# A change to a kernel

A Trainium2 kernel in Tile. Each change is traced through the code before it is run; then its result is given, and at the end why.

## The inputs

From the reference program:

~~~python
D_MODEL = 1024
BATCH = 1
SEQ = 512
DEPTH = 2
DEC_BATCH = 8
DEC_SEQ = 16
PAST_LEN = 256
CHUNK = 64
N_PREV_CHUNKS = 8
WINDOW = N_PREV_CHUNKS * CHUNK
BAND = (N_PREV_CHUNKS + 1) * CHUNK
N_HEADS = 8
HEAD_DIM = 64
ATTN_W = N_HEADS * HEAD_DIM
CONV_W = 512
CONV_K = 3
REL_CLIP = 128
N_REL = 2 * REL_CLIP + 1
D_FF = 2816
EPS = 1e-6
NEG_INF = -1e30
IN_COLS = 3 * CONV_W + 3 * ATTN_W + 2 * D_MODEL
kernel_name = "hybrid_shortconv_chunkband_macaron_step"
_drawn_inputs = setup_inputs
def setup_inputs(seed: int = 0) -> dict:
    key = jax.random.key(seed)
    ks = jax.random.split(key, 24)
    f32 = jnp.float32
    kv_rows = min(WINDOW, PAST_LEN)
    def nrm(k, shape, scale):
        return jax.random.normal(k, shape, f32) * scale
    def gain(k, shape):
        return 1.0 + 0.02 * jax.random.normal(k, shape, f32)
    return {
        "x_prompt": nrm(ks[0], (BATCH, SEQ, D_MODEL), 1.0),
        "x_sample": nrm(ks[1], (DEC_BATCH, DEC_SEQ, D_MODEL), 1.0),
        "cache_k": nrm(ks[2], (DEPTH, DEC_BATCH, kv_rows, N_HEADS, HEAD_DIM), 1.0),
        "cache_v": nrm(ks[3], (DEPTH, DEC_BATCH, kv_rows, N_HEADS, HEAD_DIM), 1.0),
        "state_conv": nrm(ks[4], (DEPTH, DEC_BATCH, CONV_K - 1, CONV_W), 1.0),
        "norm_ffn1": gain(ks[5], (DEPTH, D_MODEL)),
        "w_ffn1_gu": nrm(ks[6], (DEPTH, D_MODEL, 2 * D_FF), D_MODEL ** -0.5),
        "w_ffn1_down": nrm(ks[7], (DEPTH, D_FF, D_MODEL), D_FF ** -0.5),
        "norm_mix": gain(ks[8], (DEPTH, D_MODEL)),
        "w_in": nrm(ks[9], (DEPTH, D_MODEL, IN_COLS), D_MODEL ** -0.5),
        "b_gate": nrm(ks[10], (DEPTH, 2 * D_MODEL), 0.02),
        "w_conv": nrm(ks[11], (DEPTH, CONV_K, CONV_W), CONV_K ** -0.5),
        "rel_bias": nrm(ks[12], (DEPTH, N_HEADS, N_REL), 0.1),
        "w_conv_out": nrm(ks[13], (DEPTH, CONV_W, D_MODEL), CONV_W ** -0.5),
        "w_attn_out": nrm(ks[14], (DEPTH, ATTN_W, D_MODEL), ATTN_W ** -0.5),
        "w_o": nrm(ks[15], (DEPTH, D_MODEL, D_MODEL), D_MODEL ** -0.5),
        "norm_ffn2": gain(ks[16], (DEPTH, D_MODEL)),
        "w_ffn2_gu": nrm(ks[17], (DEPTH, D_MODEL, 2 * D_FF), D_MODEL ** -0.5),
        "w_ffn2_down": nrm(ks[18], (DEPTH, D_FF, D_MODEL), D_FF ** -0.5),
        "norm_final": gain(ks[19], (D_MODEL,)),
    }
def setup_inputs(seed=0):
    import zlib
    import numpy as np
    out = dict(_drawn_inputs(seed))
    spreads = {}
    factors = {'norm_ffn1': 3.304,
     'b_gate': 29.241,
     'rel_bias': 20.466,
     'norm_ffn2': 5.412,
     'norm_final': 8.049}
    for name, (base, spread) in spreads.items():
        noise = np.random.default_rng([zlib.crc32(name.encode()), seed]).standard_normal(out[name].shape)
        drawn = base * np.exp(spread * noise) if base else spread * noise
        out[name] = __import__('jax').numpy.asarray(drawn.astype(out[name].dtype))
    for name, factor in factors.items():
        out[name] = (out[name] * factor).astype(out[name].dtype)
    return out
~~~

## The kernel

This version passes the check below. Parts that the changes do not touch are left out, as marked.

~~~python
from contextlib import ExitStack
import numpy as np
import concourse.bass as bass
import concourse.tile as tile
from concourse import mybir
from concourse._compat import with_exitstack
from concourse.masks import make_identity
F32 = mybir.dt.float32
F32R = mybir.dt.float32r
AF = mybir.ActivationFunctionType
ALU = mybir.AluOpType
PSUM = bass.MemoryType.PSUM
P = 128
D = 1024
L = 2
SEQ = 512
NB = 8
TS = 16
T = SEQ + NB * TS
HT = T // 2
PAST = 256
H = 8
HD = 64
AW = H * HD
CW = 512
FF = 2816
KT = D // P
FT = FF // P
FH = FT // 2
CT = CW // P
CHUNK = 64
CLIP = 128
CH = 1024
EPS = 1e-6
NEG = -1e30
USEG = 2 + TS
NP = KT // 2
NT = T // P
FFNS = {"a0": ((4, 4, 4, 4, 4, 2), 4), "b0": ((2, 4, 4, 4, 8), 0),
        "a1": ((4, 4, 4, 4, 4, 2), 0), "b1": ((3, 4, 4, 4, 4, 3), 0)}
PARTS = slice(0, 3 * P), slice(3 * P, T)
TURNS = (
    ("r0d1", "g3e1", "g3e2", "g3e2", "g3e2"), ("g0e3", "g1e2", "g1e3", "g1e3", "g1e3"),
    ("g2e3", "g2e4", "g2e7", "g2e7", "g2e7"), ("g0e3", "g0e4", "g0e7", "g0e7", "g0e7"),
)
ROWS = (1, 2)
XT4, XN6, XT7, X21, X22, X11, XT5 = range(7)
UW = 2 + SEQ + NB * USEG
O_G1, O_GM, O_G2, O_GF = 0, L * KT, 2 * L * KT, 3 * L * KT
O_BG = O_GF + KT
O_WC = O_BG + L * 2 * KT
O_ST = O_WC + L * 3 * CT
NSM = O_ST + L * CT * NB * 2
def chunk_at(name, j):
    at = 0
    for n in FFNS[name][0]:
        if j < at + n:
            return at, n
        at += n
def by_seven(name, j):
    at, n = chunk_at(name, j)
    return n == 4 and at >= FFNS[name][1] and at + n < FT
def ffn_order(name):
    chunks, plain = FFNS[name]
    out, held, j0 = [], [], 0
    for n in chunks:
        ms = list(range(KT)) if held else []
        step = max(2, -(-KT // n))
        for j in range(j0, j0 + n):
            out.append(("std" if j < plain else "gu", j))
            if ms and by_seven(name, held[0]):
                for _ in range((ROWS if n > 2 else (1, 1)).count(j - j0)):
                    out.append(("rows", (ms[:4], held)))
                    ms = ms[4:]
            elif ms:
                out.append(("down", [(m, held) for m in ms[:step]]))
                ms = ms[step:]
        held = list(range(j0, j0 + n))
        j0 += n
    return out + [("cut", None)] + [("down", [(m, held)]) for m in range(KT)]
def mixer_order():
    mix = lambda *rows: ("mix", rows)
    out = [("v", None)] + [mix(("q", p), ("k", p)) for p in range(AW // P)]
    for c in range(0, CT, 2):
        out += [mix(("C", c + i), ("V", c + i)) for i in range(2)] + [mix(("B", c), ("B", c + 1))]
    gates = [mix(("g", m), ("g", m + 1)) for m in range(0, 2 * KT, 2)]
    out += gates[:2] + [("co", m) for m in range(4)]
    for i, g in enumerate(gates[2:]):
        name, m = ("co", 4 + 2 * i) if i < 2 else ("ao", 2 * i - 4)
        out += [g, (name, m), (name, m + 1)]
    return out + [("o", m) for m in range(KT)]
def kinds():
    out = []
    def plain(n):
        out.extend([8] * (n // 8) + [n % 8] * (n % 8 > 0))
    def ffn(name):
        held = 0
        for what, a in ffn_order(name):
            if what == "gu":
                plain(held)
                held = 0
                out.append("gu")
            elif what == "std":
                held += 2 * KT
            elif what == "cut":
                plain(held)
                held = 0
            elif what == "rows":
                plain(held)
                held = 0
                out.append("gu")
            else:
                held += sum(len(js) for _, js in a)
        plain(held)
    for l in range(L):
        ffn(f"a{l}")
        held = 0
        for what, _ in mixer_order():
            if what == "mix":
                plain(held)
                held = 0
                out.append("mix")
            else:
                held += {"v": KT * AW // P, "o": KT}.get(what, CT)
        plain(held)
        ffn(f"b{l}")
    return out
def two(ps):
    return ps[:, :, :HT]
def halves(t):
    return t.rearrange("p (a b) -> p a b", a=2)
@with_exitstack
def trunk(ctx: ExitStack, tc: tile.TileContext, xin, wst, small, pbias, samplebias, kcache, vcache,
          yout, ko, vo, co):
    nc = tc.nc
    PE, DVE, ACT, POOL, SP = nc.tensor, nc.vector, nc.scalar, nc.gpsimd, nc.sync
    cp = ctx.enter_context(tc.tile_pool(name="cp", bufs=1))
    xp = ctx.enter_context(tc.tile_pool(name="xp", bufs=1))
    hp = ctx.enter_context(tc.tile_pool(name="hp", bufs=KT))
    wp = ctx.enter_context(tc.tile_pool(name="wp", bufs=3))
    tp = ctx.enter_context(tc.tile_pool(name="tp", bufs=4))
    sp = ctx.enter_context(tc.tile_pool(name="sp", bufs=2))
    ps = ExitStack()
    banks = {}
    def layout(name, pairs):
        ps.close()
        banks.clear()
        for tag, n in (("acc", 2 * pairs), ("pr", 4 - 4 * pairs), ("att", 4)):
            if n:
                banks[tag] = ps.enter_context(
                    tc.tile_pool(name=f"{tag}{name}", bufs=n, space=PSUM, reuse_waits="tile"))
    ORDERED = {mybir.EngineType.PE, mybir.EngineType.DVE, mybir.EngineType.Activation}
    def acc(name):
        return banks["acc"].tile([P, 2, 512], F32, tag="acc", name=name)
    def att(name):
        return banks["att"].tile([P, 512], F32, tag="att", name=name)
    def pr(name):
        return banks["pr"].tile([P, 512], F32, tag="pr", name=name)
    def tmp(name):
        return tp.tile([P, UW], F32, tag="t", name=name)[:, :T]
    def split(hi, lo, src):
        ACT.copy(hi, src)
        DVE.tensor_tensor(out=lo, in0=src, in1=hi.bitcast(F32), op=ALU.subtract)
    slabs, n = [], 0
    for kind in kinds():
        if kind in ("gu", "mix"):
            slabs += [(kind, n, i) for i in range(4)]
            n += 2
        else:
            slabs.append(("plain", n, kind * P))
            n += 1
    assert n == wst.shape[0]
    raws, ready = [], []
    sums, pool, spool = {}, [None], [None]
    def load(i):
        while len(raws) <= i:
            n = len(raws)
            raw = wp.tile([P, CH], F32, tag="raw", name=f"raw{n}", bufs=3)
            raws.append(raw)
            SP.dma_start(raw, wst[n])
        return raws[i]
    def add(out, a, b):
        DVE.tensor_tensor(out=out, in0=a, in1=b, op=ALU.add)
    h1, h2 = slice(0, CH // 2), slice(CH // 2, CH)
    whole = slice(0, CH)
    sources = {}
    def source(i):
        if i >= len(slabs):
            return None
        if i not in sources:
            kind, n, arg = slabs[i]
            ra = load(n)
            if kind == "plain":
                sources[i] = [(ra, slice(0, arg))]
            elif arg == 0:
                sources[i] = [(ra, whole)]
            else:
                rb = load(n + 1)
                if arg == 1 and kind == "gu":
                    st = sums[n] = pool[0].tile([P, CH], F32, tag="s65", name=f"s65_{n}", bufs=1)
                    add(st[:, h2], rb[:, h1], rb[:, h2])
                    add(st[:, h1], st[:, h2], ra[:, h1])
                    sources[i] = [(st, whole)]
                elif arg == 1:
                    flush()
                    st = sums[n] = spool[0].tile([P, CH // 2], F32, tag="s6", name=f"s6_{n}", bufs=1)
                    add(ra[:, h1], ra[:, h1], rb[:, h1])
                    add(st, ra[:, h1], rb[:, h2])
                    add(rb[:, h1], rb[:, h1], rb[:, h2])
                    sources[i] = [(st, h1), (rb, h1)]
                elif arg == 2:
                    if kind == "gu":
                        add(ra[:, h1], ra[:, h1], rb[:, h1])
                    add(ra[:, h2], sums.pop(n)[:, h1], ra[:, h2])
                    sources[i] = [(ra, whole)]
                else:
                    sources[i] = [(rb, h2)]
        return sources[i]
    pending = []
    def prep(i):
        if i < len(ready) or i >= len(slabs):
            return
        assert i == len(ready)
        parts = source(i)
        hi = wp.tile([P, CH], F32R, tag="whi", name=f"whi{i}", bufs=3)
        lo = wp.tile([P, CH], F32R, tag="wlo", name=f"wlo{i}", bufs=3)
        ready.append((hi, lo))
        o = 0
        for src, c in parts:
            d = slice(o, o + c.stop - c.start)
            o = d.stop
            ACT.copy(hi[:, d], src[:, c])
            pending.append((lo[:, d], src[:, c], hi[:, d]))
    def flush():
        for lo, src, hi in pending:
            DVE.tensor_tensor(out=lo, in0=src, in1=hi.bitcast(F32), op=ALU.subtract)
        pending.clear()
    used = [0]
    def slab(hold=False):
        flush()
        i = used[0]
        used[0] += 1
        while len(ready) < min(i + 2, len(slabs)):
            prep(len(ready))
            flush()
        prep(i + 2)
        if not hold:
            flush()
        return ready[i], slabs[i]
    def ahead():
        source(len(ready))
    def begin():
        prep(used[0] + 2)
    def quiet():
        used[0] += 1
        return ready[used[0] - 1]
    def chunk():
        return slab()[0]
    hold = [False]
    class Tiles:
        def __init__(self):
            self.cur = None
            self.at = self.n = 0
        def take(self):
            if self.at == self.n:
                self.cur, (kind, _, width) = slab(hold[0])
                assert kind == "plain"
                self.at, self.n = 0, width // P
            j = self.at
            self.at += 1
            return tuple(c[:, j * P : (j + 1) * P] for c in self.cur)
    tiles = Tiles()
    def soon():
        return tc.high_priority(offset=300)
    def multiply(ps, ws, xs, first, last):
        (wh, wl), (xh, xl) = ws, xs
        for j, (w, x) in enumerate(((wh, xh), (wh, xl), (wl, xh))):
            for a in range(2):
                PE.matmul(ps[:, a, :HT], w, x[:, a * HT : (a + 1) * HT],
                          start=first and j == 0, stop=last and j == 2)
    def steps(ps, ops, at=()):
        n = len(ops)
        for k, (xh, xl) in enumerate(ops):
            if k in at:
                at[k]()
            multiply(ps, tiles.take(), (xh, xl), k == 0, k == n - 1)
            yield
    def product(ps, ops, at=()):
        for _ in steps(ps, ops, at):
            pass
    def block(ps, s, half, ops, ks, start, stop):
        for kp in ks:
            w = [z[:, (half * NP + kp) * P : (half * NP + kp + 1) * P] for z in s]
            xh, xl = ops(kp)
            for j, (a, b) in enumerate(((w[0], xh), (w[0], xl), (w[1], xh))):
                PE.matmul(ps, a, b, start=start and kp == 0 and j == 0,
                          stop=stop and kp == NP - 1 and j == 2, skip_group_check=True)
    sm = cp.tile([P, NSM], F32, name="sm")
    ACT.dma_start(sm, small)
    ident = cp.tile([P, P], F32, name="ident")
    make_identity(nc, ident)
    ones = cp.tile([P, P], F32, name="ones")
    POOL.memset(ones, 1.0)
    epst = cp.tile([P, 1], F32, name="epst")
    POOL.memset(epst, EPS)
    early = cp.tile([P, 1], F32, name="early")
    less = cp.tile([P, L * KT], F32, name="less")
    POOL.tensor_scalar(out=less, in0=sm[:, O_GM : O_GM + L * KT], scalar1=-1.0, scalar2=None, op0=ALU.mult)
    x = [xp.tile([P, T], F32, name=f"x{k}") for k in range(KT)]
    for k in range(KT):
        SP.dma_start(x[k], xin[:, k, :])
        if k == 0:
            raws.append(wp.tile([P, CH], F32, tag="raw", name="raw0", bufs=3))
# ... lines 314 to 316 left out
    def norm(name, goff, ssum):
        out = []
        for k in range(KT):
            g = sm[:, goff + k : goff + k + 1]
            hi = hp.tile([P, T], F32R, tag="hhi", name=f"hhi{name}_{k}")
            lo = hp.tile([P, T], F32R, tag="hlo", name=f"hlo{name}_{k}")
# ... lines 323 to 334 left out
        st.caps = sp.tile([P, T], F32, tag="rr", name=f"caps{name}", bufs=2)
        st.rr = sp.tile([P, T], F32, tag="rr", name=f"rr{name}", bufs=2)
        def sums():
            st.sums([ssum], st.bank)
            st.roots()
            st.turn(ssum, st.r)
        def spread():
            for a in range(2):
                c = slice(a * HT, (a + 1) * HT)
                ps = pr(f"nbc{name}_{a}")[:, :HT]
                PE.matmul(ps, ones, ssum[:, c], start=True, stop=True)
                ACT.copy(st.rr[:, c], ps)
        return out, st, (sums, spread)
    class Stats:
        def __init__(self, name):
            self.name = name
            self.s = sp.tile([P, NT], F32, tag="nrms", name=f"nrms{name}", bufs=3)
            self.r = sp.tile([P, NT], F32, tag="ninv", name=f"ninv{name}", bufs=2)
        def sums(self, parts, ps):
            self.ps = ps
            for c in range(NT):
                for i, z in enumerate(parts):
                    PE.matmul(ps[:, c : c + 1], z[:, c * P : (c + 1) * P], ones[:, 0:1],
                              start=i == 0, stop=i == len(parts) - 1)
        def roots(self):
            ACT.activation(self.s, self.ps[:, :NT], AF.Sqrt, bias=epst[:, 0:1], scale=1.0 / D)
            DVE.reciprocal(self.r, self.s)
        def turn(self, out, r):
            n = out.shape[1] // P
            DVE.tensor_tensor(out=out.rearrange("p (c t) -> p c t", c=n),
                              in0=ident.unsqueeze(1).to_broadcast([P, n, P]),
                              in1=r.unsqueeze(2).to_broadcast([P, n, P]), op=ALU.mult)
    def scaled(out, ps, rr):
        DVE.tensor_tensor(out=halves(out), in0=two(ps), in1=halves(rr), op=ALU.mult)
    class Expand(Stats):
        def __init__(self, fp, name, goff, prev):
            super().__init__(name)
            self.fp, self.goff, self.prev = fp, goff, prev
            self.ssum = fp.tile([P, T], F32, tag="ssum", name=f"ssum{name}", bufs=1)
            self.rho = fp.tile([P, T], F32, tag="rho", name=f"rho{name}", bufs=1)
            self.ops, self.late = [], []
            self.sq = self.rest = self.rr = None
            self.known = False
        def final(self, m, square=True):
            kp, odd = divmod(m, 2)
            n = f"{self.name}_{kp}"
            if not odd:
                self.E = self.fp.tile([P, 3, HT], F32, name=f"xe{n}", tag="even", bufs=1)
                hi = self.fp.tile([P, 7, HT], F32R, name=f"xhi{n}", tag=f"xhi{kp}")
                lo = self.fp.tile([P, 7, HT], F32R, name=f"xlo{n}", tag=f"xlo{kp}")
                self.ops.append((hi, lo))
            else:
                O = self.fp.tile([P, 5, HT], F32, name=f"xo{n}", tag="odd", bufs=1)
            E = self.E
# ... lines 389 to 393 left out
            B = O[:, 3:5] if odd else E[:, 0:3:2]
# ... lines 395 to 413 left out
                def rest():
                    ACT.copy(hi[:, 0:3], O[:, 0:3])
                    self.late.append((lo[:, 0:3], O[:, 0:3], hi[:, 0:3]))
                    if end:
                        self.flush()
# ... lines 419 to 425 left out
        def flush(self):
            for lo, src, hi in self.late:
                DVE.tensor_tensor(out=lo, in0=src, in1=hi.bitcast(F32), op=ALU.subtract)
            self.late.clear()
        def weights(self, m):
            if m == KT - 3:
                source(used[0] + 3)
            elif m == KT - 1:
                self.flush()
                ahead()
                flush()
                begin()
        def square(self, m):
            if m == 0:
                ACT.activation(self.ssum, x[0], AF.Square)
            else:
                self.sq = tmp(f"sq{self.name}_{m}")
                ACT.activation(self.sq, x[m], AF.Square)
        def add(self):
            if self.sq is not None:
                add(self.ssum, self.ssum, self.sq)
            self.sq = None
        def total(self, ps):
            self.sums([self.ssum], ps)
        def root(self):
            ACT.activation(self.s, self.ps[:, :NT], AF.Sqrt, bias=epst[:, 0:1], scale=1.0 / D)
        def diagonal(self):
            DVE.reciprocal(self.r, self.s)
            if self.prev is not None:
                DVE.tensor_tensor(out=self.r, in0=self.r, in1=self.prev.s, op=ALU.mult)
            self.turn(self.ssum, self.r)
        def spread(self, ps):
            for a in range(2):
                c = slice(a * HT, (a + 1) * HT)
                PE.matmul(ps[a], ones, self.ssum[:, c], start=True, stop=True)
            for a in range(2):
                ACT.copy(self.rho[:, a * HT : (a + 1) * HT], ps[a])
            ACT.activation(early, epst, AF.Silu)
            self.known = True
        def inverse(self):
            self.rr = sp.tile([P, T], F32, tag="rr", name=f"rr{self.name}", bufs=2)
            DVE.tensor_tensor(out=self.rr, in0=self.rho, in1=self.prev.rr, op=ALU.mult)
    def opening(fp, name, goff, n, put, tails):
# ... lines 469 to 471 left out
        whi, wlo = (wp.tile([P, CH], F32R, tag=f"w{t}", name=f"w{t}0", bufs=3) for t in ("hi", "lo"))
        ready.append((whi, wlo))
        for k in range(KT):
            g = sm[:, goff + k : goff + k + 1]
            hi = hp.tile([P, T], F32R, tag="hhi", name=f"hhi{name}_{k}")
            lo = hp.tile([P, T], F32R, tag="hlo", name=f"hlo{name}_{k}")
# ... lines 478 to 490 left out
        def out(i):
# ... lines 492 to 500 left out
            u = tmp(f"u{name}_{j}") if j > 1 else sp.tile([P, T], F32, tag="rr", name=f"u{name}_{j}", bufs=2)
# ... lines 502 to 507 left out
        def begun():
            ex.total(att(f"nps{name}"))
            ex.root()
            ex.diagonal()
        at = {2: {4: begun}, 3: {1: lambda: ex.spread([att(f"nbc{name}_{a}")[:, :HT] for a in range(2)])}}
# ... lines 513 to 542 left out
        def parts(j, u):
            hi = hp.tile([P, T], F32R, tag="hhi", name=f"ahi{name}_{j}")
            lo = hp.tile([P, T], F32R, tag="hlo", name=f"alo{name}_{j}")
            split(hi, lo, u)
            put(j, (hi, lo))
# ... lines 548 to 552 left out
        def new(i):
            return bank(f"m{i}{n}")[:, :HT]
        def mul(ps, s, half, x, start):
            for ks in (range(NP // 2), range(NP // 2, NP)):
                block(ps, s, half, x, ks, start, True)
                yield
        def weights():
            with tc.high_priority(offset=150):
                return chunk()
# ... lines 562 to 588 left out
    def gate_up(fp, n, ex, first, turned, tails, put, j, pair, later, at):
        pa, pb, pc = (att(f"p{i}{n}")[:, :HT] for i in "abc")
        def cap(name):
            return fp.tile([P, 2, HT], F32, tag="cap", name=f"{name}{n}", bufs=5)
        def mul(ps, s, half, x, ks, start, stop):
            block(ps, s, half, lambda kp: tuple(z[:, x] for z in ex.ops[kp]), ks, start, stop)
        def spot(name):
            step(later, f"g{at}{name}")
# ... lines 597 to 633 left out
            def third():
                mul(pc, s2, 1, X22, every, False, True)
                add(u[:, t2], pc, u2)
# ... lines 637 to 690 left out
        def tail(weights=True):
# ... lines 692 to 694 left out
            hi = hp.tile([P, T], F32R, tag="hhi", name=f"ahi{n}")
            lo = hp.tile([P, T], F32R, tag="hlo", name=f"alo{n}")
# ... lines 697 to 708 left out
    class Pair:
        def __init__(self, fp, name, i, later, spots):
            self.fp, self.name, self.i, self.later, self.spots = fp, name, i, later, spots
            self.E, self.X, self.done = None, {}, 0
        def product(self, n, u, g, hi, lo):
            if self.E is None:
                z = self.E = self.fp.tile([P, 3, HT], F32, name=f"de{n}", tag="even", bufs=1)
# ... lines 716 to 718 left out
            else:
                z = self.O = self.fp.tile([P, 5, HT], F32, name=f"do{n}", tag="odd", bufs=1)
# ... lines 721 to 728 left out
        def low(self, lo, hi, z):
            DVE.tensor_tensor(out=lo, in0=z, in1=hi.bitcast(F32), op=ALU.subtract)
        def keep(self, kinds, hi, lo):
            for i, kind in enumerate(kinds):
                c = slice(i * HT, (i + 1) * HT)
                self.X[kind] = hi[:, c], lo[:, c]
        def rest(self):
            E, O = self.E, self.O
# ... lines 737 to 741 left out
            hi, lo = (hp.tile([P, T], F32R, tag=f"h{i}", name=f"t{i}{self.name}") for i in ("hi", "lo"))
# ... lines 743 to 747 left out
            hi, lo = (self.fp.tile([P, HT], F32R, tag=f"t4{i}{self.i}", name=f"t4{i}{self.name}", bufs=1)
# ... lines 749 to 754 left out
    def step(later, place):
        for p in later:
            while p.done < 5 and p.spots[p.done] == place:
                next(p.work)
                p.done += 1
    def down_rows(fp, n, ms, pairs, tails, later):
        A, B = (acc(f"d{i}{n}") for i in "ab")
# ... lines 762 to 765 left out
        def mul(ps, s, half, kind, start):
            for u in range(2):
                for i, pair in enumerate(pairs):
                    kp = half * NP + 2 * u + i
                    wh, wl = (z[:, kp * P : (kp + 1) * P] for z in s)
                    xh, xl = pair.X[kind]
                    for j, (w, y) in enumerate(((wh, xh), (wh, xl), (wl, xh))):
                        PE.matmul(ps[u], w, y, start=start and i == 0 and j == 0,
                                  stop=i == 1 and j == 2, skip_group_check=True)
        def place(name):
            step(later, f"r{int(second)}{name}")
        def tail():
            for t in tails:
                t(False)
            tails.clear()
        def stage(name, ps, scale=0.5):
            z = fp.tile([P, 2, HT], F32, tag="cap", name=f"{name}{n}", bufs=5)
            if ps is A:
                ACT.activation(z, two(A), AF.Copy, scale=scale)
            else:
                for u in range(2):
                    ACT.activation(z[:, u], ps[u], AF.Copy, scale=scale)
            return z
        def send(z, r, cols):
            for u in range(2):
                POOL.dma_start(x[ms[2 * u + r]][:, cols], z[:, u], accum_op=ALU.add)
        def take(ps, r, cols, scale=0.5):
            for u in range(2):
                xs = x[ms[2 * u + r]][:, cols]
                DVE.scalar_tensor_tensor(out=xs, in0=ps[u], scalar=scale, in1=xs, op0=ALU.mult, op1=ALU.add)
# ... lines 796 to 832 left out
    def ffn(name, fp, ex, goff, after, end=False):
        act, tails, later, pairs = {}, [], [], {}
        first_two = FFNS[name][0][-1] == 4
        nxt = None
        chunks, plain = FFNS[name]
        last = FT - chunks[-1]
        hold[0] = True
        mode = ExitStack()
        free = min(j for j in range(FT) if by_seven(name, j)) + 2
        def order(engines):
            mode.close()
            mode.enter_context(tc.manual_schedule(engines=engines))
# ... lines 845 to 908 left out
    def mixer(l, after):
        with tc.tile_pool(name=f"yp{l}", bufs=1, reuse_waits="tile") as yp, \
             tc.tile_pool(name=f"op{l}", bufs=1, reuse_waits="tile") as op:
            yas = yp.tile([P, CT, T], F32, name=f"ya{l}")
            h, st, stats = norm(f"m{l}", O_GM + l * KT, yas[:, 0, :])
            rr = st.rr
            ycp = [yp.tile([P, 2, T], F32, name=f"yc{l}_{c}") for c in range(CT // 2)]
# ... lines 916 to 919 left out
            cs = st.caps[:, t1], st.caps[:, t2], op.tile([P, HT], F32, name=f"c5{l}")
            gates = {}
            def sigmoid(g, m, scale=1.0):
                bg = O_BG + l * 2 * KT + m
                ACT.activation(g, g, AF.Sigmoid, bias=sm[:, bg : bg + 1], scale=scale)
            layout(f"a{l}", 0)
            with tc.tile_pool(name=f"mp{l}", bufs=2, reuse_waits="tile") as mp:
                cn = mp.tile([P, CT, 2 * (1 + NB)], F32, name=f"cn{l}", bufs=1)
                rr2 = mp.tile([P, T], F32, name=f"rr2{l}", bufs=1)
                def pair(n, *given):
                    return seven(f"{l}_{n}", pr, ops.X, *cs, *given)
                def upper(u):
                    return lambda pb: add(u[:, t1], pb, cs[0]), lambda pc: add(u[:, t2], pc, cs[1])
                def lower(g, scale=-1.0):
                    def by(c, src):
                        DVE.scalar_tensor_tensor(out=g[:, c], in0=src, scalar=scale, in1=rr[:, c],
                                                 op0=ALU.mult, op1=ALU.mult)
                    def second(pa):
                        add(g[:, t2], pa, cs[2])
                        by(t2, g[:, t2])
                    return second, lambda pa: by(t1, pa)
                def both(n, u, g, third, last, scale=-1.0):
                    (up1, up2), (lo2, lo1) = upper(u), lower(g, scale)
                    def end1(pc):
                        up2(pc)
                        third()
                    def end2(pa):
                        lo1(pa)
                        last()
                    return pair(n, up1, lo2, end1, end2)
                def gate_pair(m):
                    u, g = gates[m], gates[m + 1] = tmp(f"g{l}_{m}"), tmp(f"g{l}_{m + 1}")
                    def third():
                        DVE.tensor_tensor(out=u, in0=u, in1=rr, op=ALU.mult)
                        sigmoid(u, m)
                    return both(f"g{m}", u, g, third, lambda: sigmoid(g, m + 1))
# ... lines 956 to 961 left out
                        def third():
                            DVE.tensor_tensor(out=u, in0=u, in1=rr, op=ALU.mult)
                            DVE.tensor_tensor(out=ycs[c], in0=ycs[c], in1=u, op=ALU.mult)
                        def last():
                            DVE.tensor_tensor(out=ycs[c + 1], in0=ycs[c + 1], in1=g, op=ALU.mult)
# ... lines 967 to 972 left out
            with tc.tile_pool(name=f"gp{l}", bufs=1, reuse_waits="tile") as gp, \
# ... lines 974 to 988 left out
    class Operands:
        def __init__(self, l, pool, h, first, second):
            self.l, self.h = l, h
            self.ts = [tuple(pool.tile([P, 3, HT], F32R, name=f"t{i}{l}_{kp}") for i in ("hi", "lo"))
                       for kp in range(NP)]
            self.a = [halves(z) for z in first]
            self.b = [halves(second[kp % len(second)]) for kp in range(NP)]
            t1, t2 = slice(0, HT), slice(HT, T)
            of_h = lambda odd, c: lambda kp: tuple(z[:, c] for z in h[2 * kp + odd])
            made = lambda i: lambda kp: tuple(z[:, i] for z in self.ts[kp])
            self.X = {"11": of_h(0, t1), "T5": of_h(0, t2), "21": of_h(1, t1), "22": of_h(1, t2),
                      "N6": made(0), "T7": made(1), "T4": made(2)}
        def gains(self, kp):
            e, o = (O_GM + self.l * KT + k for k in (2 * kp, 2 * kp + 1))
            return sm[:, e : e + 1], sm[:, o : o + 1], less[:, o - O_GM : o - O_GM + 1]
        def minus(self, out, a, s, b):
            DVE.scalar_tensor_tensor(out=out, in0=a, scalar=s, in1=b, op0=ALU.mult, op1=ALU.subtract)
        def parts(self, hi, lo, z):
            ACT.copy(hi, z)
            DVE.tensor_tensor(out=lo, in0=z, in1=hi.bitcast(F32), op=ALU.subtract)
        def early(self, kp):
            a, b = self.a[kp], self.b[kp]
            ge, _, no = self.gains(kp)
            ACT.activation(b[:, 1], x[2 * kp][:, HT:], AF.Copy, scale=ge)
            self.minus(a[:, 1], x[2 * kp][:, :HT], ge, b[:, 1])
            self.minus(a[:, 0], x[2 * kp + 1][:, HT:], no, a[:, 1])
            self.parts(*(z[:, 0] for z in self.ts[kp]), a[:, 0])
        def late(self, kp):
            a, b = self.a[kp], self.b[kp]
            _, go, no = self.gains(kp)
            self.minus(b[:, 0], x[2 * kp + 1][:, HT:], go, b[:, 1])
            self.minus(b[:, 1], x[2 * kp + 1][:, :HT], no, a[:, 0])
            self.parts(*(z[:, 1:3] for z in self.ts[kp]), b)
        def t5(self, kp):
            self.parts(*(z[:, HT:] for z in self.h[2 * kp]), self.a[kp][:, 1])
    def outputs(l, gp, X, st, cs, ycs, yas, sigmoid, gates):
        rr, t1, t2 = st.rr, slice(0, HT), slice(HT, T)
        spare = [gp.tile([P, 2, T], F32, name=f"mm{l}_{i}") for i in range(2)]
# ... lines 1027 to 1064 left out
        def parts(pool, tag, name, src):
            hi, lo = (pool.tile([P, T], F32R, tag=f"{tag}{i}", name=f"{name}{i}") for i in ("hi", "lo"))
            split(hi, lo, src)
            return hi, lo
        def out(m, y, then=None):
            py = acc(f"py{l}_{m}")
            product(py, y)
            if then:
                then()
            g = gates[m]
            if m < KT:
                DVE.tensor_tensor(out=halves(mm[m]), in0=two(py), in1=halves(g), op=ALU.mult)
            else:
                DVE.tensor_tensor(out=halves(g), in0=two(py), in1=halves(g), op=ALU.mult)
                add(mm[m - KT], mm[m - KT], g)
            flush()
        yc, ya, mo = [], [], []
        def take(y, name, srcs):
            for c, src in enumerate(srcs):
                y.append(parts(gp, f"y{c}", f"{name}{l}_{c}", src))
        def give(ms):
            for m in ms:
                mo.append(parts(hp, "h", f"m{l}_{m}", mm[m]))
# ... lines 1088 to 1098 left out
    def attention(l, h, norms, stats, ops, mp, yas, ycp, both, others):
# ... lines 1100 to 1102 left out
        NQ = SEQ // P
        KS = PAST + TS
        bd = mp.tile([P, NB, npair, 2 * TS], F32, name=f"bd{l}", bufs=1)
        POOL.memset(bd, 0.0)
        ks = mp.tile([P, npair, NB * TS], F32, name=f"ks{l}", bufs=1)
        qa, ka = {}, {}
        def qk(p):
            q = qa[p] = mp.tile([P, T], F32, name=f"q{l}_{p}", tag="q")
            k = ka[p] = mp.tile([P, T], F32, name=f"k{l}_{p}", tag="k")
            def queries():
                DVE.scalar_tensor_tensor(out=q, in0=q, scalar=HD ** -0.5, in1=rr, op0=ALU.mult, op1=ALU.mult)
                for e in range(2):
                    r = slice(e * HD, (e + 1) * HD)
                    POOL.tensor_copy(bd[r, :, p, e * TS : (e + 1) * TS],
                                     q[r, SEQ:].rearrange("p (b t) -> p b t", b=NB))
            def keys():
                POOL.dma_start(ko[l, :, p, :], k)
                POOL.tensor_copy(ks[:, p, :], k[:, SEQ:])
            return both(f"qk{p}", q, k, queries, keys)
        def work():
            for p in range(1, npair):
                yield from qk(p)
            yield from others
        def fill(n):
            for _ in range(n):
                next(stream, None)
# ... lines 1129 to 1143 left out
        vs = [mp.tile([P, AW], F32, name=f"v{l}_{t}", bufs=1) for t in range(nt)]
# ... lines 1145 to 1158 left out
        def scores(p):
            heads = [2 * p + e for e in range(2)]
            bias, ss, st = [], [], []
            for hh in heads:
                n = f"{l}_{hh}"
                bias.append(mp.tile([P, SEQ], F32, name=f"bias{n}", tag="bias"))
                POOL.dma_start(bias[-1], pbias[l, hh])
                POOL.memset(bias[-1][0:CHUNK, SEQ - CHUNK :], NEG)
                ss.append(mp.tile([P, offs[-1] + SEQ], F32, name=f"s{n}", tag="s") if p % 2
                          else ycp[hh % 2].rearrange("p a t -> p (a t)"))
                st.append(mp.tile([P, 4, NQ], F32, name=f"st{n}", tag="st", bufs=4))
# ... lines 1170 to 1190 left out
        def weigh(hh, s, st):
            parts = [(offs[i], (i + 1) * P) for i in range(NQ)]
            softmax(s, st, parts)
            for i, (o, w) in enumerate(parts):
                ACT.activation(s[:, o : o + w], s[:, o : o + w], AF.Copy, scale=st[:, 3, i : i + 1])
            weights[hh] = s
        def values(p):
            pt = [mp.tile([P, offs[-1] + SEQ], F32, name=f"pt{l}_{2 * p + e}", tag="pt") for e in range(2)]
            at = [sum(P * (NQ - i) for i in range(j)) for j in range(NQ)]
            def turn(j, e):
                w = (NQ - j) * P
                s = weights[2 * p + e]
                ptp = att(f"ptp{l}_{2 * p + e}_{j}")[:, :w]
                for i in range(j, NQ):
                    PE.transpose(ptp[:, (i - j) * P : (i - j + 1) * P],
                                 s[:, offs[i] + j * P : offs[i] + (j + 1) * P], ident)
                with soon():
                    (ACT.copy if e else DVE.tensor_copy)(pt[e][:, at[j] : at[j] + w], ptp)
# ... lines 1209 to 1235 left out
        sbias = mp.tile([P, KS], F32, name=f"sbias{l}", bufs=1)
        POOL.dma_start(sbias, samplebias[l])
        G = 4
        held, ptx = {}, [None]
        def sscores(b):
            n = f"{l}_{b}"
            kcs = []
            for e, tag in enumerate("qk"):
                kc = mp.tile([P, T], F32, name=f"kc{n}_{e}", tag=tag)
                kcs.append(kc[:, : npair // 2 * KS].rearrange("p (a k) -> p a k", k=KS))
                SP.dma_start(kcs[e][:, :, :PAST], kcache[l, b, :, e * npair // 2 : (e + 1) * npair // 2])
            vraw = mp.tile([P, offs[-1] + SEQ], F32, name=f"vc{n}", tag="s")
# ... lines 1248 to 1250 left out
            vn = mp.tile([P, SEQ], F32, name=f"vn{n}", tag="bias")[:TS, :AW]
# ... lines 1252 to 1258 left out
            box = mp.tile([P, offs[-1] + SEQ], F32, name=f"ss{n}", tag="pt")
            s = box[:, :KS]
            st = mp.tile([P, 4, NQ], F32, name=f"sst{n}", tag="st", bufs=4)
# ... lines 1262 to 1312 left out
    def softmax(s, st, parts):
        n = len(parts)
        with soon():
            DVE.tensor_scalar(out=st[:, 1, :n], in0=st[:, 0, :n], scalar1=-1.0, scalar2=None, op0=ALU.mult)
        for i, (o, w) in enumerate(parts):
            ACT.activation(s[:, o : o + w], s[:, o : o + w], AF.Exp, bias=st[:, 1, i : i + 1],
                           accum_out=st[:, 2, i : i + 1])
        with soon():
            DVE.reciprocal(st[:, 3, :n], st[:, 2, :n])
    def conv(l, c, pair, upper, c5, rr2, cn, y):
# ... lines 1323 to 1325 left out
        u = tp.tile([P, UW], F32, name=f"u{n}", tag="t")
# ... lines 1327 to 1329 left out
        def minus(out, a, b):
            DVE.scalar_tensor_tensor(out=out, in0=a, scalar=-1.0, in1=b, op0=ALU.mult, op1=ALU.mult)
        def third(pc):
            half(pc)
            DVE.tensor_tensor(out=ct, in0=ct, in1=rr2, op=ALU.mult)
            minus(u[:, 2 + HT : 2 + SEQ], y[:, HT:SEQ], ct[:, HT:SEQ])
            minus(us[:, :, 2:], samp(y), samp(ct))
# ... lines 1337 to 1351 left out
    class Final:
        def __init__(self):
            self.st = Stats("f")
            self.ssum = [pool[0].tile([P, c.stop - c.start], F32, tag=t, name=f"fsum{a}", bufs=1)
                         for a, (c, t) in enumerate(zip(PARTS, ("ssum", "rho")))]
        def all(self, ops):
            ws = [[tiles.take() for _ in ops] for m in range(KT)]
            flush()
            rr = sp.tile([P, PARTS[0].stop], F32, tag="rr", name="frr", bufs=2)
            A, B = PARTS
# ... lines 1362 to 1396 left out
        def product(self, a, m, ops, ws):
            n = PARTS[a].stop - PARTS[a].start
            self.pd = att(f"pdf{a}_{m}")[:, :n]
            for k, ((xh, xl), (wh, wl)) in enumerate(zip(ops, ws)):
                for j, (w, z) in enumerate(((wh, xh), (wh, xl), (wl, xh))):
                    PE.matmul(self.pd, w, z[:, PARTS[a]], start=k == 0 and j == 0,
                              stop=k == len(ops) - 1 and j == 2)
        def take(self, a, m, added):
            xm = x[m][:, PARTS[a]]
            DVE.scalar_tensor_tensor(out=xm, in0=self.pd, scalar=0.5, in1=xm, op0=ALU.mult, op1=ALU.add)
            self.sq = self.ssum[a] if m == 0 else tmp(f"sqf{a}_{m}")[:, : xm.shape[1]]
            ACT.activation(self.sq, xm, AF.Square)
            if m and added:
                add(self.ssum[a], self.ssum[a], self.sq)
        def add(self, z, start=False, stop=False):
            for b in range(2):
                PE.matmul(self.ps[:, b : b + 1], z[:, b * P : (b + 1) * P], ones[:, 0:1],
                          start=start, stop=stop)
        def root(self, a):
            cs = slice(PARTS[a].start // P, PARTS[a].stop // P)
            ACT.activation(self.st.s[:, cs], self.ps, AF.Sqrt,
                           bias=epst[:, 0:1], scale=1.0 / D)
        def turn(self, a):
            cs = slice(PARTS[a].start // P, PARTS[a].stop // P)
            DVE.reciprocal(self.st.r[:, cs], self.st.s[:, cs])
            self.st.turn(self.ssum[a], self.st.r[:, cs])
        def spread(self, a):
            ps = att(f"nbcf{a}")[:, : PARTS[a].stop - PARTS[a].start]
            PE.matmul(ps, ones, self.ssum[a], start=True, stop=True)
            return ps
        def out(self, k, c, rr):
            DVE.scalar_tensor_tensor(out=x[k][:, c], in0=x[k][:, c], scalar=sm[:, O_GF + k : O_GF + k + 1],
                                     in1=rr, op0=ALU.mult, op1=ALU.mult)
            (ACT if c == PARTS[1] and k % 2 else SP).dma_start(yout[:, k, c], x[k][:, c])
    fp = ExitStack()
    def open_pool(name):
        pool[0] = fp.enter_context(tc.tile_pool(name=name, bufs=1, reuse_waits="tile"))
# ... lines 1434 to 1440 left out
        def after(st):
            open_pool(f"fp{l}")
            return Expand(pool[0], f"b{l}", O_G2 + l * KT, st)
# ... lines 1444 to 1451 left out
def _cols(w):
    k, m = w.shape
    return w.reshape(k // P, P, m // P, P).transpose(2, 0, 1, 3)
def _stream(i):
    def chunks(tiles):
        if not tiles:
            return np.zeros((0, P, CH), np.float32)
        t = np.concatenate([z.reshape(-1, P, P) for z in tiles])
        t = np.concatenate([t, np.zeros((-len(t) % 8, P, P), t.dtype)])
        return t.reshape(-1, 8, P, P).transpose(0, 2, 1, 3).reshape(-1, P, CH)
# ... lines 1462 to 1493 left out
        held = []
# ... lines 1495 to 1510 left out
    def cols(a):
        return a.reshape(-1, P).T
# ... lines 1513 to 1524 left out
_OUTS = {
# ... lines 1526 to 1530 left out
def kernel(**inputs):
# ... lines 1532 to 1535 left out
    for name, a in _layout(inputs).items():
        a = np.ascontiguousarray(a)
        arrays[f"in_{name}"] = a
        args.append(nc.dram_tensor(f"in_{name}", a.shape, mybir.dt.from_np(a.dtype), kind="ExternalInput").ap())
    for name, shape in _OUTS.items():
        args.append(nc.dram_tensor(f"out_{name}", shape, F32, kind="ExternalOutput").ap())
# ... lines 1542 to 1561 left out
~~~

## The check

Each version is built for the chip and then run in the instruction-level simulator with its race detector on. The run must end, and the outputs must be finite and agree with the reference within bounds. A version can fail by a data race, a semaphore race, a deadlock, NaN or inf, wrong values, a read of memory that it has not written, or a refusal by the build. The simulator fills memory that was never written with NaN and refuses most reads of bytes that still belong to an earlier tile. Tile gives a tile its slot at its first write; tiles of one tag take their slots in the order in which the code first writes them, while other ready work may be reordered; a deadlock over slots is found when the kernel is built.

## Change 1, to the kernel above

~~~diff
--- before.py
+++ after.py
@@ -36,8 +36,8 @@
 USEG = 2 + TS
 NP = KT // 2
 NT = T // P
-FFNS = {"a0": ((4, 4, 4, 4, 4, 2), 4), "b0": ((2, 4, 4, 4, 8), 0),
-        "a1": ((4, 4, 4, 4, 4, 2), 0), "b1": ((3, 4, 4, 4, 4, 3), 0)}
+FFNS = {"a0": ((4, 4, 4, 4, 3, 3), 4), "b0": ((2, 4, 4, 4, 8), 0),
+        "a1": ((3, 4, 4, 4, 4, 3), 0), "b1": ((3, 4, 4, 4, 4, 3), 0)}
 PARTS = slice(0, 3 * P), slice(3 * P, T)
 TURNS = (
     ("r0d1", "g3e1", "g3e2", "g3e2", "g3e2"), ("g0e3", "g1e2", "g1e3", "g1e3", "g1e3"),
~~~

### Trace

1. The diff has one hunk with two entries.
 - `FFNS["a0"]` goes from (4,4,4,4,4,2) to (4,4,4,4,3,3), with plain still 4.
 - `FFNS["a1"]` goes from (4,4,4,4,4,2) to (3,4,4,4,4,3), with plain still 0. This is b1's tuple.
 - Touched through them: `ffn_order`, `by_seven`, `kinds`, the slab list, the held activations (tags `hhi`/`hlo`, 8 slots), the `acc` banks, and `free`, `last` and `first_two` in `ffn`. No tile shape changes.

2. Totals. a0: 16+3+3 = 22. a1: 3+16+3 = 22. Both equal FT = 22, so each j is visited once and `chunk_at` always returns. `first_two` asks whether the last chunk is 4; it was false with 2 and is false with 3.

3. a0 by hand.
 - Chunk 0: four `std`.
 - Chunk 4..7: held 0..3 is not by seven (at 0 < 4), step 2, eight downs over four trips.
 - Chunks 8 and 12: rows at offsets 1 and 2.
 - Chunk 16..18: held 12..15 has n = 4 and 16 < 22, so rows; `ROWS` gives offsets 1 and 2, and both exist for n = 3.
 - Chunk 19..21: held 16..18 has n = 3, so plain downs with step max(2, 3) = 3: m = 0..2, 3..5, 6..7.
 - Cut, then eight downs over 19..21. Every m is covered for every j.

4. a1 by hand. Chunk 0..2 is plain. Chunk 3..6 does downs with step 2. Chunks 7, 11 and 15 do rows. Chunk 19..21 does rows for 15..18. Then come the cut and eight downs. `free` moves from 2 to 5, which is b1's value.

5. Does the slab list follow? In a0's last chunk a trip needs 3·3 = 9 tiles, so `plain(9)` gives slabs of 8 and 1, then again 8 and 1, then 6, and after the cut 8, 8, 8. `take` moves on when `self.at == self.n`: after 8 it gets the width-128 slab with n = 1, and then `gu` starts on a fresh slab. The counts line up. The host stream must pack the same way; `_stream` and `_layout` are partly left out. The visible `-len(t) % 8` padding matches `plain`, and `assert n == wst.shape[0]` guards the count.

6. Can a one-tile slab upset the rotation of three? `slab` prepares i+1 and i+2 when i is taken. whi of i+2 reuses the slot of i-1, whose matmuls are already issued. `raw` is a strict sequence of loads; a plain slab uses one raw and a `gu` two, and `s65` is written after the previous `sums.pop`. Two plain slabs in a row already occur in v and in the final downs. No cycle appears here.

7. Slots of `hhi` inside a0. Chunk 12's pairs each take one tile in `rest`. Chunk 16 adds three, and chunk 19 three more: at most 8 even if all overlapped, and the pairs' two are finished by the second rows at offset 2 of chunk 16. This fits.

8. Slots at the end of a0 and a1, where `norm` writes eight new `hhi` tiles while held activations live until down 7. Held grows from 2 to 3, so five slots are free and hi[5] must wait for down 7. Is that a deadlock under fixed engine order? Down 7 needs the `acc` slot of down 5 (2 bufs), released by the update of x[5], which hi[5] itself needs and therefore follows. Its weights sit in the third slab, split at the latest when the first was taken and flushed at the latest at the second. So PE reaches down 7 without anything behind hi[5]. With four held this would close a cycle (hi[4] before x[5]); three is the largest that does not. Lines 323 to 334 and the loop in `ffn` are left out, so the exact interleaving is not visible.

9. Do `TURNS` places exist? Pairs come only from chunks of 4, so g0..g3 exist in their own chunk. The following chunk has at least 3 trips, and the next-chunk places used are g0 and g1, before rows at offset 1. a1's first seven chunk follows a plain one, as in b1 and b0. The row selection is left out.

10. a1's first chunk now takes the pairless `tail` with an `Expand`, as b0 and b1 do. The tail lines are left out, and no printed line shows a dependence that breaks. `weights(m)` belongs to `Expand`, and the printed `after` building one is for b; the ends of a0 and a1 lead to `norm`.

11. Rows of chunk 12 add into x by `POOL.dma_start(... accum_op=ALU.add)`, then plain downs update x on DVE. Both go through the x tiles, so Tile orders them. The sums agree with the reference; only the grouping of rounding changes.

12. Weighing: no fault is certain in the printed lines. The riskiest access is the norm's sixth `hhi` tile against three held activations, closed by the two `acc` buffers of step 8. What remains is unseen code in `ffn` handling a plain chunk after seven chunks. The forecast is a pass.

Verdict before the run: it passes the check (chance of passing: 67 in 100).

### Result

The version passed the check.

## Why change 1 passed

A near version deadlocked:

~~~text
DeadlockException: Deadlock detected!
Tile whi681_26811 (needed by I-26813, InstTensorCopy from kernel.py::232) is waiting for a slot of tag 'whi' of pool 'wp' (bufs=3); all of that tag's slots are held by whi678_26739, whi679_26772, whi680_26795.
Tile pdf0_4_26882 (needed by I-26883, InstMatmult from kernel.py::1402) is waiting for a slot of tag 'att' of pool 'attg1' (bufs=4); all of that tag's slots are held by pdf0_0_26816, pdf0_1_26831, pdf0_2_26848, pdf0_3_26865.
If the tiles on a line above must be live at the same time, raise bufs= for their tag or give some of them another tag.
  line 1542, in kernel: with tile.TileContext(nc) as tc:
~~~

From that version to this one:

~~~diff
--- before.py
+++ after.py
@@ -37,6 +37,6 @@
 NP = KT // 2
 NT = T // P
-FFNS = {"a0": ((4, 4, 4, 4, 4, 2), 4), "b0": ((2, 4, 4, 4, 8), 0),
-        "a1": ((2, 4, 4, 4, 4, 4), 0), "b1": ((2, 4, 4, 4, 4, 4), 0)}
+FFNS = {"a0": ((4, 4, 4, 4, 3, 3), 4), "b0": ((2, 4, 4, 4, 8), 0),
+        "a1": ((3, 4, 4, 4, 4, 3), 0), "b1": ((3, 4, 4, 4, 4, 3), 0)}
 PARTS = slice(0, 3 * P), slice(3 * P, T)
 TURNS = (
~~~

`Final.all` is where the near version's `b1` tuple breaks. It takes every down weight first: `ws = [[tiles.take() for _ in ops] for m in range(KT)]`. `product` then reads those weights for both `PARTS`, so `pdf1_m` needs the same slabs as `pdf0_m`, and none is free until the second part uses it.

The printed code decides the rule: slabs taken there must not exceed `bufs=3` of `whi` and `wlo`. With a last b1 chunk of three, 8 × 3 = 24 tiles fill exactly three slabs of eight, and `prep` stops at `len(slabs)`. The passing kernel already had `"b1": ((3, 4, 4, 4, 4, 3), 0)`, and the change keeps it.

The near version ended b1 with 4: 32 tiles, four slabs. Its message shows `whi681` waiting while `whi678`, `whi679` and `whi680` hold the tag. `pdf0_4` waits on `pdf0_0` to `pdf0_3`, likely because their DVE readers stand behind the subtract that needs `whi681`.

The new a0 and a1 tuples still sum to 22, every (m, j) is covered once, and three held activations leave five `hhi` slots for `norm`. The run confirms that these orders complete.

On a chip. No chip run of this version is shown, and a pass in the simulator leaves that open.

The trace in hindsight. The forecast was right. Steps 2 to 5 hold, and their counts recompute: sums of 22, `free` 5, slabs of 8 and 1 twice, 6, then 8, 8, 8. Step 7 counts too few `hhi` tiles: `tail` in `gate_up` prints one for every j, so chunk 12 takes four besides the two of `rest`, and with three and three more an overlap of all would need 12, not 8. The fit rests on chunk 12's tiles being released in time, which the pass shows.

The trace did not examine `Final.all`, the place where the near version failed; step 6 only argued that the slot of i-1 has its matmuls issued, which would not hold there with a fourth slab.

Step 8's remarks that four held "would close a cycle" and that three is the largest are false: the near version ended a1 with four held, and its build went past that `norm`, since its message names only `whi` and `att` tiles at the end of b1 and no `hhi` tile. Steps 8, 9 and 10 rested on left-out lines; the pass settles the `norm` interleaving, the `TURNS` places and a1's pairless first chunk, in the simulator.

To carry over. When the chunk sizes of a feed-forward schedule change, count the weight slabs that any stage takes before its first matmul and keeps for a second pass, and compare that with the `bufs` of their tag; here the last b1 chunk times `KT`, over eight, must not exceed three.
